# A change to a kernel

A Trainium2 kernel in Tile for eight cores. Each change is traced through the code before it is run; then its result is given, and at the end why.

## The inputs

From the reference program:

~~~python
D_MODEL = 1024
BATCH = 1
SEQ = 1024
DEPTH = 1
CHUNK = 64
Q_BLOCK = 128
A_HEADS = 8
A_HEAD_DIM = 64
A_WIDTH = A_HEADS * A_HEAD_DIM
KV_LATENT = 128
IDX_HEADS = 8
IDX_DIM = 64
TOPK_MAX = 256
B_HEADS = 8
B_HEAD_DIM = 64
B_WIDTH = B_HEADS * B_HEAD_DIM
W_LORA = 64
A_LORA = 64
G_LORA = 128
D_FF = 4 * D_MODEL
RMS_EPS = 1e-6
GN_EPS = 64e-5
N_IN_A = A_WIDTH + KV_LATENT + IDX_HEADS * IDX_DIM + IDX_DIM + IDX_HEADS
N_IN_B = 3 * B_WIDTH + W_LORA + A_LORA + G_LORA
N_IN = N_IN_A + N_IN_B
MIX_WIDTH = A_WIDTH + B_WIDTH
kernel_name = 'hybrid_dsa_rwkv7_adaln_block'
_first_inputs = setup_float32
~~~

The reference program's inputs, by name, type and shape, before any split over the cores:

~~~text
x: bfloat16 [1, 1024, 1024]
c: bfloat16 [1, 1024]
w_ada: bfloat16 [1, 1024, 6144]
b_ada: bfloat16 [1, 6144]
g_mix: bfloat16 [1, 1024]
g_ffn: bfloat16 [1, 1024]
w_in: bfloat16 [1, 1024, 3016]
g_q: bfloat16 [1, 64]
g_k: bfloat16 [1, 64]
g_kv: bfloat16 [1, 128]
w_uk: bfloat16 [1, 128, 8, 64]
w_uv: bfloat16 [1, 128, 8, 64]
mu_shift: bfloat16 [1, 1792]
w0: bfloat16 [1, 512]
w2: bfloat16 [1, 64, 512]
a0: bfloat16 [1, 512]
a2: bfloat16 [1, 64, 512]
g2: bfloat16 [1, 128, 512]
k_k: bfloat16 [1, 512]
k_a: bfloat16 [1, 512]
r_k: bfloat16 [1, 8, 64]
ln_w: bfloat16 [1, 512]
ln_b: bfloat16 [1, 512]
w_out: bfloat16 [1, 1024, 1024]
w_ff1: bfloat16 [1, 1024, 4096]
w_ff2: bfloat16 [1, 4096, 1024]
~~~

## The kernel

This version passes the check below. Parts that the changes do not touch are left out, as marked.

~~~python
import numpy as np
import ml_dtypes
import concourse.bass as bass
from concourse import mybir
BF = mybir.dt.bfloat16
F32 = mybir.dt.float32
ALU = mybir.AluOpType
ACTF = mybir.ActivationFunctionType
AX = mybir.AxisListType
CORES = ("core_a", "core_b", "hbm")
G8 = [list(range(8))]
NA = 1224
NIT1, NIT2 = 9, 10
DEC = float(np.exp(-0.5))
def input_shard_spec():
    c8 = CORES
    return {
        "x": (None, c8, None),
        "c": (None, c8),
        "w_ada": (None, c8, None),
        "w0": (None, c8),
        "a0": (None, c8),
# ... lines 23 to 60 left out
class Arena:
    def __init__(self, pool, size):
        self.pool, self.live, self.size, self.peak = pool, [], size, 0
    def reserve(self, nbytes, lo=0):
        nbytes = (nbytes + 31) // 32 * 32
        at = lo
        for o, n in sorted(self.live):
            if at + nbytes <= o:
                break
            at = max(at, o + n)
        assert at + nbytes <= self.size, (at, nbytes, sorted(self.live))
        self.live.append((at, nbytes))
        self.peak = max(self.peak, at + nbytes)
        return at, nbytes
    def fits(self, nbytes):
        at = 0
        for o, n in sorted(self.live):
            if at + nbytes <= o:
                return True
            at = max(at, o + n)
        return at + nbytes <= self.size
    def t(self, shape, dt, name, bufs=1, group=None, lo=0):
        n = 1
        for d in shape[1:]:
            n *= d
        r = Ring(self, shape, dt, name, bufs, self.reserve(((n * (4 if dt == F32 else 2)) + 31) // 32 * 32 * bufs, lo))
        if group is not None:
            group.append(r)
        return r if bufs > 1 else r.new()
    def free(self, group):
        for r in group:
            self.live.remove(r.span)
        group.clear()
class Ring:
    def __init__(self, arena, shape, dt, name, bufs, span):
        self.a, self.shape, self.dt, self.name, self.bufs, self.span, self.k = arena, shape, dt, name, bufs, span, 0
    def new(self):
        self.k += 1
        return self.a.pool.tile(list(self.shape), self.dt, name="%s_%d" % (self.name, self.k), tag=self.name,
                                bufs=self.bufs, offset=self.span[0])
def kernel(tc, ins, outs):
    nc = tc.nc
    V, S, T, P, SY = nc.vector, nc.scalar, nc.tensor, nc.gpsimd, nc.sync
# ... lines 104 to 109 left out
    def bc(ap, n, axis=None):
        sh = list(ap.shape)
        if axis is None:
            return ap.unsqueeze(len(sh)).broadcast_to(sh + [n])
        return ap.unsqueeze(axis).broadcast_to(sh[:axis] + [n] + sh[axis:])
    def dep(inst, on):
        tc.add_manual_dep(
            inst.ins, on.ins.name,
            mybir.DependencyInfo(mybir.DependencyClass.Sync, mybir.DependencyReason.DATA),
            reason="prefetch pacing",
        )
    from contextlib import ExitStack
    with ExitStack() as es:
# ... lines 123 to 125 left out
        def ps(name, dt=F32, tag="a"):
            return pps.tile([128, 512 if dt == F32 else 1024], dt, name=name, tag="ps" + tag, bufs={"a": 3, "b": 4, "l": 1}[tag])
        def psb(name, dt=F32):
            return ps(name, dt, "b")
        AK = []
# ... lines 131 to 167 left out
        S.dma_start(out=wada[:], in_=ins["w_ada"][0, :, 0:2048])
# ... lines 169 to 175 left out
        AM = cbt[:, 0:256].rearrange("p (a f) -> p a f", a=4)
        LM = cbt[:, 256:640].rearrange("p (l f) -> p l f", l=6)
        BLK = cbt[:, 640:768]
        SCAN = cbt[:, 768:1280]
        IDC = cbt[:, 1280:1344]
# ... lines 181 to 185 left out
        def rsqp(o, tmp, i, scale, n):
            V.tensor_scalar(tmp, i, scale, 1e-6, ALU.mult, ALU.add)
            P.tensor_tensor(out=o, in0=tmp, in1=nh[:, 0:n], op=ALU.pow)
        def rsq(o, tmp, i, scale, eps):
            S.activation(tmp, i, ACTF.Ln, scale=scale, bias=cst[:, eps:eps + 1])
            S.activation(o, tmp, ACTF.Exp, scale=-0.5)
# ... lines 192 to 197 left out
        V.tensor_tensor(out=sil[:, 2:3], in0=cvec[:], in1=sil[:, 3:4], op=ALU.mult)
        V.tensor_copy(silh[:, 0:1], sil[:, 2:3])
        V.tensor_tensor(out=silh[:, 1:2], in0=sil[:, 2:3], in1=silh[:, 0:1], op=ALU.subtract)
        V.tensor_copy(identf[:], ident[:])
        vecs = ar.t([128, 64], F32, "vecs", group=H)
        def ada(lo, hi, nm, w, tag="a"):
# ... lines 204 to 208 left out
            am_i = V.tensor_reduce(out=am[:], in_=pm[:, 0:2 * n].rearrange("p (j t) -> p j t", t=2), axis=AX.X, op=ALU.add)
            ag = ar.t([128, 8, n], F32, "ag" + nm, group=H if nm == "a" else AT)
            with tc.collective(replica_groups=G8, shared_outs=[ag[:]], sems=1) as cc:
                (recv,) = cc.sems
# ... lines 213 to 240 left out
        st = ar.t([128, 4], F32, "st", group=H)
        S.activation(junk[:], x_t[:], ACTF.Square, accum_out=st[:, 0:1])
        rsq(st[:, 2:3], st[:, 1:2], st[:, 0:1], 1.0 / 1024, 1)
        prb = ps("prb")
# ... lines 245 to 251 left out
        V.tensor_tensor(out=xr[:], in0=pxT[:].rearrange("p (j t) -> p j t", j=8), in1=bc(rb[:], 8, 1), op=ALU.mult)
        s1 = ar.t([128, 8], F32, "s1", group=H)
        V.scalar_tensor_tensor(out=s1[:], in0=modf[:, 8:16], scalar=1.0, in1=gvec[:, 0:8], op0=ALU.add, op1=ALU.mult)
        hhi = ar.t([128, 8, 128], BF, "hhi", group=H)
        hlo = ar.t([128, 8, 128], BF, "hlo", group=H)
        for j in range(8):
            if j % 2:
                hhi_i = S.activation(hhi[:, j, :], xr[:, j, :], ACTF.Identity, bias=modf[:, j:j + 1], scale=s1[:, j:j + 1])
            else:
                V.tensor_scalar(hhi[:, j, :], xr[:, j, :], s1[:, j:j + 1], modf[:, j:j + 1], ALU.mult, ALU.add)
        with tc.collective(replica_groups=G8, shared_outs=[hall[:]], sems=1) as cc:
# ... lines 263 to 281 left out
        AT = []
# ... lines 283 to 291 left out
        with tc.manual_schedule(engines={mybir.EngineType.PE}):
# ... lines 293 to 300 left out
            def rkv(i, X):
                pb_ = psb("prkv%d" % i)
                for hf in range(2):
                    for j in range(8):
                        T.matmul(pb_[64 * hf:64 * hf + 64, :].rearrange("p (r t) -> p r t", r=4), wB[:, j, 64 * i:64 * i + 64],
                                 hall[:, 4 * hf:4 * hf + 4, j, :], start=(j == 0), stop=(j == 7))
                raw = rawR.new()
                V.memset(raw[0:64, 0:1], 0.0)
                S.activation(raw[:, 1:513], pb_[:], ACTF.Copy, scale=par[:, i:i + 1])
                V.tensor_copy(raw[64:128, 0:1], raw[0:64, 512:513])
                V.scalar_tensor_tensor(out=X[:], in0=pb_[:], scalar=der[:, i:i + 1], in1=raw[:, 0:512], op0=ALU.mult, op1=ALU.add)
            def qproj(nm, col, tag="a"):
# ... lines 313 to 315 left out
                if nm == "q":
                    S.activation(sq[:].rearrange("p h d -> p (h d)"), pq[:], ACTF.Square)
                    qs_ = ar.t([128, 3, 8], F32, "qs_", group=H)
                    V.tensor_reduce(out=qs_[:, 0, :], in_=sq[:], axis=AX.X, op=ALU.add)
# ... lines 320 to 323 left out
                    src = qf[:]
                else:
                    src = pq[:].rearrange("p (h d) -> p h d", h=8)
                S.copy(q2[:, 0, :, 0, :], src)
# ... lines 328 to 330 left out
                E = P
# ... lines 332 to 335 left out
            def qtrans(nm, q2, tag="a"):
                for z in range(2 if nm == "q" else 1):
                    pt = ps("ptq", BF, tag)
                    for h in range(8):
                        T.transpose(pt[:, 128 * h:128 * h + 128], q2[:, z, h, :, :].rearrange("p a f -> p (a f)"), ident[:])
                    S.copy(stk[nm][:, z].rearrange("p h t -> p (h t)"), pt[:])
            def proj(p, lo, hi, n0=0):
                for z, hh in enumerate((hhi, hlo)):
                    for j in range(8):
                        T.matmul(p[:, 0:hi - lo], hh[:, j, :], wA[:, j, lo:hi], start=(j == 0 and z == 0), stop=(j == 7 and z == 1))
# ... lines 346 to 377 left out
            ks = ar.t([128, 4], F32, "ks", group=H)
            S.activation(junk[:, 0:128], pk[:, 0:128], ACTF.Square, accum_out=ks[:, 0:1])
            rsq(ks[:, 2:3], ks[:, 1:2], ks[:, 0:1], 1.0 / 128, 1)
            ckv = ar.t([128, 128], F32, "ckv", group=H0)
# ... lines 382 to 389 left out
            for gi in range(2):
                V.tensor_tensor_reduce(out=pv8[:, gi, 0:8], in0=plp[:, 8 * gi:8 * gi + 8], in1=tabt[:, 60:68], scale=1.0, scalar=0.0, op0=ALU.mult, op1=ALU.add, accum_out=pv8[:, gi, 8:9])
                V.tensor_tensor(out=xs[:, gi, 0:1], in0=pv8[:, gi, 8:9], in1=par[:, 8 + gi:9 + gi], op=ALU.mult)
                V.scalar_tensor_tensor(out=lxf[:, gi, :], in0=plo[:, 128 * gi:128 * gi + 128], scalar=der[:, 3 + gi:4 + gi], in1=xs[:, gi, 0:128], op0=ALU.mult, op1=ALU.add)
# ... lines 394 to 418 left out
            sq = ar.t([128, 8, 64], F32, "sq", group=H)
            S.activation(sq[:].rearrange("p h d -> p (h d)"), pkf[:], ACTF.Square)
            rk_ = ar.t([128, 3, 8], F32, "rk_", group=H)
            V.tensor_reduce(out=rk_[:, 0, :], in_=sq[:], axis=AX.X, op=ALU.add)
# ... lines 423 to 445 left out
            for half in range(2):
                psc = ps("psc", tag="l")
                pend = []
                for h in range(9):
                    if h < 8:
# ... lines 451 to 453 left out
                        if h % 2:
                            V.tensor_scalar(rl[:], pr_[:], 0.0, wab[:, 0, h:h + 1], ALU.max, ALU.mult)
                        else:
                            S.activation(rl[:], pr_[:], ACTF.Relu, scale=wab[:, 0, h:h + 1])
                        pend.append((h, rl))
                    if h >= 2:
                        for hh, r_l in ([pend.pop(0)] if h < 8 else pend):
                            T.matmul(psc[:], dgs[:, hh, :], r_l[:], start=(hh == 0), stop=(hh == 7))
                hs = slice(512 * half, 512 * half + 512)
                jk = relR.new()
                V.tensor_tensor_reduce(out=jk[:, 0:512], in0=psc[:], in1=iot[:, hs], scale=1.0, scalar=-3e38, op0=ALU.subtract, op1=ALU.max, accum_out=bs_[:, 8 + half:9 + half])
                V.tensor_tensor_reduce(out=sc[:, hs], in0=psc[:], in1=iot[:, hs], scale=1.0, scalar=3e38, op0=ALU.add, op1=ALU.min, accum_out=bs_[:, 10 + half:11 + half])
            V.tensor_tensor(out=bs_[:, 0:1], in0=bs_[:, 8:9], in1=bs_[:, 9:10], op=ALU.max)
            V.tensor_tensor(out=bs_[:, 1:2], in0=bs_[:, 10:11], in1=bs_[:, 11:12], op=ALU.min)
# ... lines 468 to 487 left out
            sqk = b1t([128, 512], BF, "sqk")
            S.activation(sqk[:], k_[:], ACTF.Square, scale=par[:, 5:6])
            pss = psb("pss")
            T.matmul(pss[:], BLK, sqk[:], start=True, stop=True)
# ... lines 492 to 539 left out
            KR = bpt([128, 4, 2, 128], BF, "KR")
# ... lines 541 to 555 left out
        for pi, pair in enumerate(((0, 1), (2, 3))):
# ... lines 557 to 561 left out
            if pi == 0:
                S.copy(tok[:, 0:2].rearrange("p w b h f -> p (w b h f)"), pt[:])
            else:
                S.activation(tok[:, 2].rearrange("p b h f -> p (b h f)"), pt[:, 0:512], ACTF.Copy, scale=-1.0)
                S.copy(tok[:, 3].rearrange("p b h f -> p (b h f)"), pt[:, 512:1024])
        QS = (slice(0, 64), slice(64, 128))
# ... lines 568 to 589 left out
        XY = [None, None]
        f4 = lambda a: a.rearrange("p b t -> p (b t)")
        def mm4(po, lhs, rhs, eye=False):
            for b in range(4):
                for c in range(2):
                    o = po[QS[c], 64 * b:64 * b + 64]
                    if eye:
                        T.matmul(o, ident[QS[c], 64 * c:64 * c + 64], IDC[QS[c], :], start=True, stop=False)
                    T.matmul(o, lhs(b)[QS[c]], rhs(b)[QS[c]], start=not eye, stop=True)
        for g in range(2):
            pX = psb("pX")
            mm4(pX, lambda b: AmL[:, 4 * g + b, 0, :], lambda b: IDC, True)
            X = XnR.new()
            S.copy(f4(X[:]), pX[:, 0:256])
            Y = YnR.new()
            V.tensor_tensor(out=Y[:], in0=AmL[:, 4 * g:4 * g + 4, 0, :], in1=bc(IDC, 4, 1), op=ALU.add)
            XY[g] = (X, Y)
        for l in range(1, 6):
            Pms = [None, None]
            for g in range(2):
                pP = psb("pP")
                X = XY[g][0]
# ... lines 612 to 614 left out
            for g in range(2):
                X, Y = XY[g]
                Pm = Pms[g]
                if l < 5:
                    pX = psb("pX")
                    mm4(pX, lambda b: Y[:, b, :], lambda b: Pm[:, b, :])
                    X = XnR.new()
# ... lines 622 to 631 left out
        for stage, nit in enumerate((NIT1, NIT2)):
            if stage == 0:
                V.memset(tp, 0.0)
            else:
                V.tensor_tensor(out=bs_[:, 7:8], in0=bs_[:, 7:8], in1=tp, op=ALU.subtract)
                V.memset(tp, 0.0)
            V.tensor_scalar(d[:], sc[:], bs_[:, 7:8], None, ALU.add)
            for _ in range(nit):
                V.tensor_tensor(out=tpn, in0=tp, in1=stp[:, it:it + 1], op=ALU.add)
                V.tensor_scalar(cj[:], d[:], tp, 0.0, ALU.is_gt, ALU.add, accum_out=cnt)
                V.scalar_tensor_tensor(out=inc, in0=cnt, scalar=768.5, in1=stm[:, it:it + 1], op0=ALU.is_le, op1=ALU.mult)
                V.tensor_tensor(out=tp, in0=tpn, in1=inc, op=ALU.add)
                it += 1
        V.tensor_tensor(out=tp, in0=tp, in1=tabt[:, 58:59], op=ALU.max)
# ... lines 646 to 658 left out
        V.tensor_tensor(out=modh[:, 1, :], in0=modf[:], in1=modh[:, 0, :], op=ALU.subtract)
        def gate(dst, base, tag="b"):
            for half in range(2):
                pgb = ps("pgb", tag=tag)
                for j in range(4):
                    jj = base + 4 * half + j
                    for z in range(2):
                        T.matmul(pgb[:, 128 * j:128 * j + 128], modh[:, z, jj:jj + 1].broadcast_to([128, 128]), ident[:], start=(z == 0), stop=(z == 1))
                S.copy(dst[:, 512 * half:512 * half + 512], pgb[:])
        V.scalar_tensor_tensor(out=s2[:], in0=modf[:, 32:40], scalar=1.0, in1=gvec[:, 8:16], op0=ALU.add, op1=ALU.mult)
# ... lines 669 to 677 left out
        def load_w(n, after=None):
            for _ in range(n):
                kind, i, src, shape = wchunk[0]
                if not ar.fits(8192):
                    break
                wchunk.pop(0)
                t = ar.t(shape, BF, "w%s%d" % (kind, i), group={"o": WO, "1": W1, "2": W2}[kind])
                d = SY.dma_start(out=t[:], in_=src)
                if after is not None:
                    dep(d, after)
                wt[kind, i] = t
# ... lines 689 to 696 left out
        UW = bpt([128, 8, 2, 64], BF, "UW")
        for hf in range(2):
            pU = psb("pU")
            for b in range(4):
                blk = hf * 4 + b
                for c in QS:
                    T.matmul(pU[c, 128 * b:128 * b + 64], Yt[hf][c, b, :], Zt[c, blk, :], start=True, stop=True)
                    T.matmul(pU[c, 128 * b + 64:128 * b + 128], Yt[hf][c, b, :], tok[c, 0, b, hf, :], start=True, stop=True)
            S.copy(UW[:, 4 * hf:4 * hf + 4].rearrange("p b a f -> p (b a f)"), pU[:])
        bon = bpt([128, 8], F32, "bon")
        pbn = psb("pbn")
        for b in range(4):
            T.matmul(pbn[:, 2 * b:2 * b + 2], rk2[:, 128 * b:128 * b + 128], rkb[:], start=True, stop=True)
        S.copy(bon[:].rearrange("p (h b) -> p h b", h=2), pbn[:, 0:8].rearrange("p (b h) -> p h b", h=2))
        pg = psb("pg")
        for blk in range(8):
            T.matmul(pg[:, 64 * blk:64 * blk + 64], lall[:, blk, 1, :], lor[:, 1, :], start=True, stop=True)
        gsb = bpt([128, 8, 64], F32, "gsb")
        S.copy(gsb[:].rearrange("p b f -> p (b f)"), pg[:])
        bv = bpt([128, 8, 64], F32, "bv")
        glw = bpt([128, 8, 64], F32, "glw")
        for hf in range(2):
            P.tensor_tensor(out=bv[:, 4 * hf:4 * hf + 4, :], in0=tok[:, 3, :, hf, :], in1=bc(bon[:, 4 * hf:4 * hf + 4], 64), op=ALU.mult)
        P.tensor_tensor(out=bv[:], in0=bv[:], in1=bc(lnb[:, 1, :], 8, 1), op=ALU.add)
        P.tensor_tensor(out=bv[:], in0=bv[:], in1=gsb[:], op=ALU.mult)
        P.tensor_tensor(out=glw[:], in0=gsb[:], in1=bc(lnb[:, 0, :], 8, 1), op=ALU.mult)
        Msb = bpt([128, 4, 2, 64], BF, "Msb")
        eCv = eC[:].rearrange("p (b q) -> p b q", q=2)
        pQ = [ps("pQ0"), ps("pQ1")]
        for q in range(2):
            for hf in range(2):
                for b in range(4):
                    blk = hf * 4 + b
                    T.matmul(pQ[q][QS[hf], 64 * b:64 * b + 64], UW[QS[q], blk, 1, :], At[QS[q], blk, 1, :], start=True, stop=True)
        Qf = bpt([128, 4, 128], F32, "Qf")
        Qt = bpt([128, 4, 128], BF, "Qt")
        pMG = [psb("pMG0"), psb("pMG1")]
        pO = [psb("pO0"), psb("pO1")]
        for blk in range(8):
            hf, b = divmod(blk, 4)
            for c in QS:
                o = pO[hf][c, 64 * b:64 * b + 64]
                T.matmul(o, At[c, blk, 3, :], tok[c, 3, b, hf, :], start=(b == 0), stop=False)
                lastO = T.matmul(o, At[c, blk, 1, :], UW[c, blk, 0, :], start=False, stop=False)
        for q in (1, 0):
            qs = slice(64 * q, 64 * q + 64)
            for hf in range(2):
                hs = slice(64 * hf, 64 * hf + 64)
                for b in range(4):
                    blk = hf * 4 + b
                    m_ = T.matmul(pMG[q][hs, 64 * b:64 * b + 64], UW[qs, blk, 1, :], tok[qs, 2, b, hf, :], start=True, stop=True)
                    dep(m_, lastO)
                    o = pMG[q][hs, 256 + 64 * b:256 + 64 * b + 64]
                    T.matmul(o, tok[qs, 1, b, hf, :], tok[qs, 3, b, hf, :], start=True, stop=False)
                    T.matmul(o, tok[qs, 2, b, hf, :], UW[qs, blk, 0, :], start=False, stop=True)
        Gh = bpt([128, 8, 2, 64], BF, "Gh")
        P.memset(Gh[:, :, 1, :], 0.0)
        Ghv = Gh[:, :, 0, :].rearrange("p (b q) f -> p b q f", q=2)
        for q in (1, 0):
            gv = pMG[q][:, 256:512].rearrange("p (b f) -> p b f", b=4)
            S.copy(Ghv[:, :, q, :], gv)
            msb_i = V.tensor_tensor(out=Msb[:, :, q, :], in0=pMG[q][:, 0:256].rearrange("p (b f) -> p b f", b=4), in1=bc(eCv[:, :, q], 64), op=ALU.mult)
        for q in range(2):
            V.tensor_tensor(out=Qf[:, :, 64 * q:64 * q + 64], in0=pQ[q][:, 0:256].rearrange("p (b t) -> p b t", b=4), in1=KR[:, :, 1, 64 * q:64 * q + 64], op=ALU.add)
        V.tensor_tensor(out=Qt[:].rearrange("p b (q f) -> p (b q) f", q=2), in0=Qf[:].rearrange("p b (q f) -> p (b q) f", q=2), in1=bc(eC[:], 64), op=ALU.mult)
        pS = [psb("pS0"), psb("pS1")]
        Zf = bpt([128, 2, 128], F32, "Zf")
        Zb = bpt([128, 8, 128], BF, "Zb")
        Ze_ = bpt([128, 64], BF, "Ze")
        Rb_ = bpt([128, 8, 64], BF, "Rb")
        Ze, Rb = Ze_[64:128], Rb_[64:128]
        yb = bpt([128, 8, 64], BF, "yb")
        P.memset(Zb[:, 0, 0:64], 0.0)
        P.memset(Zf[:, 0, 0:64], 0.0)
        V.tensor_copy(Zb[:, 0, 64:128], IDC)
        V.tensor_copy(Zf[:, 0, 64:128], IDC)
        pR = pS[0]
        lt = S.preload_act_table_set("natural_log_exp_and_others")
        dep(lt, last_tanh)
        def group_norm(hf):
            bs = slice(4 * hf, 4 * hf + 4)
            Of = bpt([128, 4, 64], F32, "Of%d" % hf)
            gs = bpt([128, 4, 4], F32, "gs%d" % hf)
            pOv = pO[hf][:, 0:256].rearrange("p (b f) -> p b f", b=4)
            V.tensor_reduce(out=gs[:, 0, :], in_=pOv, axis=AX.X, op=ALU.add)
            V.tensor_scalar(gs[:, 1, :], gs[:, 0, :], 1.0 / 64, None, ALU.mult)
            V.tensor_tensor(out=Of[:], in0=pOv, in1=bc(gs[:, 1, :], 64), op=ALU.subtract)
            osq = bpt([128, 4, 64], F32, "osq%d" % hf)
            S.activation(osq[:].rearrange("p b f -> p (b f)"), Of[:].rearrange("p b f -> p (b f)"), ACTF.Square)
            V.tensor_reduce(out=gs[:, 2, :], in_=osq[:], axis=AX.X, op=ALU.add)
            E = V if hf else P
            E.tensor_tensor(out=Of[:], in0=Of[:], in1=glw[:, bs, :], op=ALU.mult)
            dep(S.activation(gs[:, 1, :], gs[:, 2, :], ACTF.Ln, scale=1.0 / 64, bias=cst[:, 2:3]), lt)
            S.activation(gs[:, 3, :], gs[:, 1, :], ACTF.Exp, scale=-0.5)
            E.tensor_tensor(out=Of[:], in0=Of[:], in1=bc(gs[:, 3, :], 64), op=ALU.mult)
            return E.tensor_tensor(out=yb[:, bs, :], in0=Of[:], in1=bv[:, bs, :], op=ALU.add)
        for ci in range(8):
            b, q = divmod(ci, 2)
            qs = QS[q]
            o = pS[ci % 2]
            for hf in range(2 if ci < 7 else 1):
                hs = QS[hf]
                T.matmul(o[hs, 0:128], ident[hs, 64 * hf:64 * hf + 64], Gh[hs, ci], start=True, stop=False)
                T.matmul(o[hs, 0:128], Msb[hs, b, q, :], Zb[hs, ci, :], start=False, stop=True)
            if ci < 7:
                V.scalar_tensor_tensor(out=Zb[:, ci + 1, :], in0=Zf[:, ci % 2, :], scalar=eC[:, ci:ci + 1], in1=o[:, 0:128], op0=ALU.mult, op1=ALU.add)
                V.scalar_tensor_tensor(out=Zf[:, (ci + 1) % 2, :], in0=Zf[:, ci % 2, :], scalar=eC[:, ci:ci + 1], in1=o[:, 0:128], op0=ALU.mult, op1=ALU.add)
            else:
                V.scalar_tensor_tensor(out=Ze, in0=Zf[0:64, ci % 2, 0:64], scalar=eC[0:64, ci:ci + 1], in1=o[0:64, 0:64], op0=ALU.mult, op1=ALU.add)
            if ci:
                for hf in range(2):
                    lastZ = T.matmul(pO[hf][qs, 64 * b:64 * b + 64], Qt[QS[hf], b, 64 * q:64 * q + 64], Zb[QS[hf], ci, 0:64], start=False, stop=(hf == 0 and ci >= 6))
            if ci == 7:
                for cj_ in range(8):
                    T.matmul(pR[64:128, 64 * cj_:64 * cj_ + 64], Zb[64:128, cj_, 64:128], Qt[64:128, cj_ // 2, 64 * (cj_ % 2):64 * (cj_ % 2) + 64], start=True, stop=True)
                S.copy(Rb.rearrange("p n t -> p (n t)"), pR[64:128, :])
        for ci in range(8):
            b, q = divmod(ci, 2)
            dep(T.matmul(pO[1][QS[q], 64 * b:64 * b + 64], Rb[:, ci, :], Ze, start=False, stop=(ci >= 6)), lastZ)
        yb0_i = group_norm(0)
        yb_i = group_norm(1)
        with tc.collective(replica_groups=G8, shared_outs=[mixB[:]], sems=1) as cc:
            (recv,) = cc.sems
            inc = cc.remote_dma_broadcast_einops(mixB[:], yb[:], remote_sem=recv, rearrange="R p S f -> S p R f")
            cc.wait_inc(recv, inc, acquire=[mixB[:]])
        ar.free(BK)
        load_w(5, last_tanh)
        load_w(4, yb_i)
        for half in range(2):
            hs = slice(512 * half, 512 * half + 512)
            dep(V.tensor_scalar(iot[:, hs], d[:, hs], tp, -1e30, ALU.is_gt, ALU.mult), msb_i)
            V.tensor_tensor(out=dist[:, hs], in0=iot[:, hs], in1=dist[:, hs], op=ALU.subtract)
        qT = stk["q"]
        po = ps("po", tag="l")
        def logits(h):
            lg = relR.new()
            for half in range(2):
                pl = ps("plg")
                hs = slice(512 * half, 512 * half + 512)
                for z in range(2):
                    T.matmul(pl[:].rearrange("p (r t) -> p r t", r=4), qT[:, z, h, :], kall[:, 4 * half:4 * half + 4, 128 * h:128 * h + 128], start=(z == 0), stop=(z == 1))
                V.tensor_tensor_reduce(out=lg[:, hs], in0=pl[:], in1=dist[:, hs], scale=-float(2.0 ** -(h + 1)), scalar=den[:, 0, h:h + 1] if half else 3e38,
                                       op0=ALU.add, op1=ALU.min, accum_out=den[:, half, h:h + 1])
            pb = pbR.new()
            S.activation(pb[:], lg[:], ACTF.Exp, scale=-1.0, bias=den[:, 1, h:h + 1], accum_out=den[:, 3, h:h + 1])
            return pb
        def av(h, pT):
            for b in range(8):
                T.matmul(po[:, 64 * h:64 * h + 64], pT[:, b, :], vall[:, b, 64 * h:64 * h + 64], start=(b == 0), stop=(b == 7))
        def normT(h0, e0, ne):
            pr = slice(h0, h0 + 2 * ne)
            V.reciprocal(den[:, 4, pr], den[:, 3, pr])
            V.tensor_tensor(out=oA[:, pr, :], in0=po[:, 128 * e0:128 * (e0 + ne)].rearrange("p (h d) -> p h d", h=2 * ne), in1=bc(den[:, 4, pr], 64), op=ALU.mult)
        def mixt(src, e0, ne, tag):
            pmx = ps("pmx", BF, tag)
            for e in range(ne):
                T.transpose(pmx[:, 128 * e:128 * e + 128], src(e), ident[:])
            V.tensor_copy(mixT[:, e0:e0 + ne].rearrange("p e t -> p (e t)"), pmx[:, 0:128 * ne])
        pbs = [logits(0)]
        gate(gt1b, 16, "a")
        for half in range(2):
            for e in (0, 1, 2, 4, 5, 6, 7, 3):
                w_ = wt["o", half][:, e, :]
                sc_i = P.tensor_tensor(out=w_, in0=w_, in1=gt1b[:, 512 * half:512 * half + 512], op=ALU.mult)
                if half and e > 1:
                    dep(sc_i, yb0_i)
        pbs.append(logits(1))
        def ppt(h):
            pb = pbs.pop(0)
            pt = ps("ppT", BF)
            for b in range(8):
                T.transpose(pt[:, 128 * b:128 * b + 128], pb[:, 128 * b:128 * b + 128], ident[:])
            pT = pTR.new()
            pTf = pT[:].rearrange("p b t -> p (b t)")
            if h == 7:
                S.copy(pTf[:, 0:512], pt[:, 0:512])
                V.tensor_copy(pTf[:, 512:1024], pt[:, 512:1024])
            elif h < 3:
                S.copy(pTf, pt[:])
            else:
                V.tensor_copy(pTf, pt[:])
            return pT
        def outp(half, es, start=False, stop=False):
            for e in es:
                T.matmul(px[half][:], mixT[:, e, :], wt["o", half][:, e, :], start=start and e == es[0], stop=stop)
        for h in range(6):
            pT = ppt(h)
            pbs.append(logits(h + 2))
            av(h, pT)
        px = [psb("px0"), psb("px1")]
        with tc.manual_schedule(engines={mybir.EngineType.PE}):
            pT = ppt(6)
            for half in range(2):
                T.matmul(px[half][:], ident[:], x_t[:, 512 * half:512 * half + 512], start=True, stop=False)
            normT(0, 0, 3)
            mixt(lambda e: oA[:, 2 * e:2 * e + 2, :].rearrange("p h d -> p (h d)"), 0, 3, "a")
            mixt(lambda e: mixB[:, 2 * e:2 * e + 2, :].rearrange("p h d -> p (h d)"), 4, 4, "a")
            av(6, pT)
            outp(0, (0, 1, 2))
            pT = ppt(7)
            outp(1, (0, 1, 2))
            outp(0, (4, 5, 6, 7))
            av(7, pT)
            outp(1, (4, 5, 6, 7))
            normT(6, 3, 1)
            mixt(lambda e: oA[:, 6:8, :].rearrange("p h d -> p (h d)"), 3, 1, "a")
        ar.free(AT)
        ar.free(AK)
        u2 = ar.t([128, 32, 128], BF, "u2")
        load_w(len(wchunk))
        x2 = ar.t([128, 1024], F32, "x2")
        fs = ar.t([128, 6], F32, "fs")
        xn = ar.t([128, 1024], BF, "xn")
        for half in range(2):
            T.matmul(px[half][:], mixT[:, 3, :], wt["o", half][:, 3, :], start=False, stop=True)
        for half in range(2):
            hs = slice(512 * half, 512 * half + 512)
            S.activation(xn[:, hs], px[half][:], ACTF.Square, accum_out=fs[:, half:half + 1])
        V.tensor_tensor(out=fs[:, 2:3], in0=fs[:, 0:1], in1=fs[:, 1:2], op=ALU.add)
        rsq(fs[:, 4:5], fs[:, 3:4], fs[:, 2:3], 1.0 / 1024, 1)
        for half in range(2):
            hs = slice(512 * half, 512 * half + 512)
            if half:
                S.activation(xn[:, hs], px[half][:], ACTF.Copy, scale=fs[:, 4:5])
            else:
                V.tensor_scalar(xn[:, hs], px[half][:], fs[:, 4:5], None, ALU.mult)
        h2 = ar.t([128, 8, 128], BF, "h2")
        urR = ar.t([128, 512], BF, "ur", bufs=2)
        ar.free(WO)
        load_w(len(wchunk))
        assert not wchunk
        ob = ar.t([128, 1024], BF, "ob")
        ph2 = [ps("ph2a", BF), psb("ph2b", BF)]
        for j in range(8):
            T.transpose(ph2[j % 2][:, 128 * (j // 2):128 * (j // 2) + 128], xn[:, 128 * j:128 * j + 128], ident[:])
        for j in range(8):
            src = ph2[j % 2][:, 128 * (j // 2):128 * (j // 2) + 128]
            if j in (1, 3, 5):
                h2_i = S.activation(h2[:, j, :], src, ACTF.Identity, bias=modf[:, 24 + j:25 + j], scale=s2[:, j:j + 1])
            else:
                h2_i = V.tensor_scalar(h2[:, j, :], src, s2[:, j:j + 1], modf[:, 24 + j:25 + j], ALU.mult, ALU.add)
        for half in range(2):
            V.tensor_copy(x2[:, 512 * half:512 * half + 512], px[half][:])
        for g in range(8):
            pu = ps("pu", tag="ab"[g % 2])
            for f in range(4):
                for j in range(8):
                    T.matmul(pu[:, 128 * f:128 * f + 128], wt["1", g][:, j, 128 * f:128 * f + 128], h2[:, j, :], start=(j == 0), stop=(j == 7))
            if g == 2:
                gate(gt2b, 40)
            ur = urR.new()
            S.activation(ur[:], pu[:], ACTF.Relu)
            V.scalar_tensor_tensor(out=u2[:, 4 * g:4 * g + 4, :].rearrange("p f t -> p (f t)"), in0=pu[:], scalar=0.0, in1=ur[:], op0=ALU.max, op1=ALU.mult)
        ar.free(W1)
        for c in range(4):
            w_ = wt["2", 4 + c][:, :, 256:512]
            P.tensor_tensor(out=w_, in0=w_, in1=bc(gt2b[:, 768:1024], 8, 1), op=ALU.mult)
        pieces = []
        for qi_, (c0, cn) in enumerate(((0, 256), (256, 256), (512, 256), (768, 256))):
            hs = slice(c0, c0 + cn)
            oall = ar.t([128, 8, cn], BF, "oall%d" % qi_)
            pf = ps("pf%d" % qi_, tag="ab"[qi_ % 2])
            for k in range(32):
                T.matmul(pf[:, 0:cn], u2[:, k, :], wt["2", 4 * (c0 // 512) + k // 8][:, k % 8, c0 % 512:c0 % 512 + cn], start=(k == 0), stop=(k == 31))
            src = pf[:, 0:cn]
            if qi_ < 3:
                V.tensor_tensor(out=gt2b[:, hs], in0=src, in1=gt2b[:, hs], op=ALU.mult)
                src = gt2b[:, hs]
            ob_i = V.tensor_tensor(out=ob[:, hs], in0=src, in1=x2[:, hs], op=ALU.add)
            with tc.collective(replica_groups=G8, shared_outs=[oall[:]], sems=1) as cc:
                (recv,) = cc.sems
                inc = cc.remote_dma_broadcast_einops(oall[:], ob[:, hs], remote_sem=recv, repeat="R p f -> S p R f")
                cc.wait_inc(recv, inc, acquire=[oall[:]])
            pieces.append((hs, oall))
            if qi_ == 2:
                continue
            for hs, oall in pieces:
                for z in range(2):
                    st_i = (SY, S)[z].dma_start(out=out[0, 512 * z:512 * z + 512, hs].rearrange("(r p) f -> p r f", p=128), in_=oall[:, 4 * z:4 * z + 4, :])
                    if len(pieces) > 1:
                        dep(st_i, ob_i)
            pieces.clear()
~~~

## The check

Each version is built for the chip and then run in the instruction-level simulator with its race detector on. The run must end, and the outputs must be finite and agree with the reference within bounds. A version can fail by a data race, a semaphore race, a deadlock, NaN or inf, wrong values, a read of memory that it has not written, or a refusal by the build. The simulator fills memory that was never written with NaN and refuses most reads of bytes that still belong to an earlier tile. Tile gives a tile its slot at its first write; tiles of one tag take their slots in the order in which the code first writes them, while other ready work may be reordered; a deadlock over slots is found when the kernel is built.

## Change 1, to the kernel above

~~~diff
--- before.py
+++ after.py
@@ -897,9 +897,10 @@
             outp(1, (0, 1, 2))
             outp(0, (4, 5, 6, 7))
             av(7, pT)
-            outp(1, (4, 5, 6, 7))
+            outp(1, (4, 5))
             normT(6, 3, 1)
             mixt(lambda e: oA[:, 6:8, :].rearrange("p h d -> p (h d)"), 3, 1, "a")
+            outp(1, (6, 7))
         ar.free(AT)
         ar.free(AK)
         u2 = ar.t([128, 32, 128], BF, "u2")
@@ -911,7 +912,10 @@
             T.matmul(px[half][:], mixT[:, 3, :], wt["o", half][:, 3, :], start=False, stop=True)
         for half in range(2):
             hs = slice(512 * half, 512 * half + 512)
-            S.activation(xn[:, hs], px[half][:], ACTF.Square, accum_out=fs[:, half:half + 1])
+            if half:
+                V.tensor_tensor_reduce(out=x2[:, hs], in0=px[half][:], in1=px[half][:], scale=1.0, scalar=0.0, op0=ALU.mult, op1=ALU.add, accum_out=fs[:, half:half + 1])
+            else:
+                S.activation(xn[:, hs], px[half][:], ACTF.Square, accum_out=fs[:, half:half + 1])
         V.tensor_tensor(out=fs[:, 2:3], in0=fs[:, 0:1], in1=fs[:, 1:2], op=ALU.add)
         rsq(fs[:, 4:5], fs[:, 3:4], fs[:, 2:3], 1.0 / 1024, 1)
         for half in range(2):
~~~

### Trace

1. The diff, hunk by hunk.
 - Hunk 1a: `outp(1, (4, 5, 6, 7))` becomes `outp(1, (4, 5))`, inside the manual PE block. It touches PSUM tile `px[1]` (tag "psb"), `mixT[:, 4:6]` and `wt["o", 1]`.
 - Hunk 1b: `outp(1, (6, 7))` is added after the last `mixt`, still inside the manual block. It touches `px[1]`, `mixT[:, 6:8]` and `wt["o", 1][:, 6:8]`.
 - Hunk 2: for half 1, the ScalarE Square into `xn[:, 512:1024]` becomes a VectorE `tensor_tensor_reduce` with both inputs `px[1][:]`, output `x2[:, 512:1024]` (F32), and accumulator `fs[:, 1:2]`.

2. Accumulation group of `px[1]`. The opening matmul is `T.matmul(px[half][:], ident[:], x_t[...], start=True, stop=False)`. Before the change e runs 0,1,2,4,5,6,7, then 3 with `stop=True`. After it e runs 0,1,2 / 4,5 / 6,7 / 3. Each e occurs once. `start=start and e == es[0]` is False by default, so no later bit clear occurs. The sum keeps its terms and order.

3. Does the PE order in the manual block form a cycle? The new order is av(7), px[1] with e=4,5, the e=3 transpose, px[1] with e=6,7. `normT(6, 3, 1)` is on VectorE and needs `po` after av(7), which precedes it on PE. The transpose needs `oA[:, 6:8]` from normT. The moved matmuls need `mixT[:, 6:8]`, copied after the earlier `mixt(..., 4, 4, "a")`, and `wt["o", 1]`, scaled on GpSimd. Neither needs anything later on PE. The tile `pmx` takes a tag "psa" slot whose earlier readers are the `ppt` and earlier `mixt` copies; none of these waits for the e=6,7 matmuls. No cycle follows from the move.

4. Are `mixT` and the weights released too early? `ar.free(AT)` and `ar.free(AK)` come in program order after the block, so the moved matmuls are traced before any reuse. `ar.free(WO)` comes later still. That closes lifetime for the moved reads.

5. Destination `x2`. It is allocated by `x2 = ar.t([128, 1024], F32, "x2")` before the squares. Half 1 of the new instruction writes `x2[:, 512:1024]`, 512 F32 elements, matching the [128, 512] of `px[1]`. Later `V.tensor_copy(x2[:, 512 * half:...], px[half][:])` overwrites both halves before `ob_i` reads `x2`. Both writers are on VectorE and tracked as a write after write. The first write of `x2` moves earlier, so its slot is taken earlier. Its bytes may belong to freed `AT` or `AK` tiles; Tile makes that first write wait on their releases. Could those releases depend on something later? The accessors are all earlier than the final px matmuls. No wait returns to `x2`.

6. `xn` half 1. Before, the Square first wrote it; now its first write is `S.activation(xn[:, hs], px[half][:], ACTF.Copy, scale=fs[:, 4:5])`. The transposes of `xn` come after that, so no read meets unwritten bytes. Half 0 is written by the Square and then by VectorE.

7. Accumulator. `fs[:, 1:2]` is written with `op1=ALU.add`, `scalar=0.0`, `scale=1.0`: the sum of px squared, in the form used at `pv8[:, gi, 8:9]`. `fs[:, 2:3]` then adds both halves. The value equals the replaced one to float32 rounding.

8. Are the operands of the new instruction legal? `in0=px[half][:], in1=px[half][:]` are two tensor inputs, and `px = [psb("px0"), psb("px1")]` places both in PSUM. The Trainium skill, on the PSUM page, states that a VectorE instruction may take at most one tensor input from PSUM; given two, the chip reads the second as zeros and reports no error. Pointer scalars and the match pairs are the exceptions, and neither applies. The same tile given twice is still two tensor inputs.

9. Does the passing code hold the same form? Its reductions `in0=psc[:], in1=iot[:, hs]`, `in0=pl[:], in1=dist[:, hs]` and `in0=plp[...], in1=tabt[...]` each have one SBUF input. Every printed VectorE two-input operation on PSUM pairs it with SBUF. So this operand pair is new to the kernel.

10. Consequence. If it were executed as the chip does, `fs[:, 1:2]` would be 0, the mean square would lose half its terms, and `xn` would be about 1.4 times too large: finite and wrong. A check of operand rules at build time meets the instruction earlier. The skill says only that the chip gives no error; it does not say whether the build refuses the form.

11. Weighing. The PE move closes, and so do `x2`, `xn` and `fs`. The double PSUM input is certain on every schedule. Forecast: the build refuses the instruction as an operand the hardware rules do not allow; the next likeliest outcome is wrong values through a zeroed second input, and a pass only if the form is modelled without that limit.

Verdict before the run: the build refuses it (chance of passing: 17 in 100).

### Result

The version was refused by the build.

~~~text
AssertionError: custom_op TENSOR_TENSOR_REDUCE: in0 and in1 are both PSUM; copy one to SBUF first
~~~

## Trying a fix

Step 8 found this fault: the message's `TENSOR_TENSOR_REDUCE` has `in0` and `in1` both equal to `px[half][:]`, both PSUM. A repair can supply one input from SBUF; the F32 half `x2[:, hs]`, already allocated, can hold the copy. No other printed VectorE line has the pair.

~~~diff
--- before.py
+++ after.py
@@ -914,5 +914,6 @@
             hs = slice(512 * half, 512 * half + 512)
             if half:
-                V.tensor_tensor_reduce(out=x2[:, hs], in0=px[half][:], in1=px[half][:], scale=1.0, scalar=0.0, op0=ALU.mult, op1=ALU.add, accum_out=fs[:, half:half + 1])
+                V.tensor_copy(x2[:, hs], px[half][:])
+                V.tensor_tensor_reduce(out=xn[:, hs], in0=px[half][:], in1=x2[:, hs], scale=1.0, scalar=0.0, op0=ALU.mult, op1=ALU.add, accum_out=fs[:, half:half + 1])
             else:
                 S.activation(xn[:, hs], px[half][:], ACTF.Square, accum_out=fs[:, half:half + 1])
~~~

The reduction now reads PSUM and SBUF, as the score reductions do, and `fs[:, 1:2]` stays the F32 sum of squares. The squares go to `xn[:, hs]`, as before the change, and are overwritten before the transposes. No tile or space is added; the later copy rewrites `x2` with equal values. The remaining risks are a refusal of the bf16 output and a fault in the moved matmuls that the refusal hid; both look small. Chance of passing: 88 in 100.

The patched version passed the check.

The run confirms that the patched version builds and agrees with the reference in the simulator; it was not run on a chip. The patch cures the fault and keeps the square of half 1 on VectorE, at the price of one more VectorE copy. The later `V.tensor_copy` of `px[1]` into `x2` now repeats that copy and could be dropped for half 1.

## Why change 1 failed

The deciding rule stands in the message, and the Trainium skill's PSUM page has its counterpart: a VectorE instruction may take at most one tensor input from PSUM. Before the change, `S.activation(xn[:, hs], px[half][:], ACTF.Square, ...)` squared both halves; it runs on ScalarE and takes one tensor input, so no second PSUM operand existed for the rule to meet.

On a chip. The build refuses this version, so no program exists and nothing reaches a chip.

The trace in hindsight. The forecast was right. Step 8 decided it, and step 9 compared the operand pair with the printed reductions. Step 10 left open whether the build refuses the form, and the message settles that it does. The run of the patched version settles for the simulator the doubts of steps 2 to 4 about the moved `outp(1, (6, 7))`, and that of step 5 about the early first write of `x2`, since both stay in it. The accumulator of step 7 was run with an SBUF second input, not with the refused pair. The first write of `xn` in step 6 was not run as traced, because the squares of half 1 go to `xn` again. Step 5 took the accessors of the freed `AT` and `AK` tiles partly from left-out lines.

To carry over. When a ScalarE square of a PSUM tile is moved to a two-input VectorE instruction, check the memory of both inputs: the same PSUM tile given twice counts as two PSUM inputs.
